# A change to a kernel

A Trainium2 kernel in Tile. Each change is traced through the code before it is run; then its result is given, and at the end why.

## The inputs

From the reference program:

~~~python
D_MODEL = 1024
BATCH = 1
SEQ = 256
DEPTH = 2
GRID_W = 64
CTX_LEN = 256
ROPE_BASE = 10000.0
N_MOD = 6
MLA_HEADS = 8
MLA_Q_RANK = 256
MLA_KV_RANK = 128
MLA_NOPE = 64
MLA_ROPE = 32
MLA_V = 64
MLA_SCALE = (MLA_NOPE + MLA_ROPE) ** -0.5
Q_BLOCK = 128
RET_HEADS = 8
RET_DK = 64
RET_DV = 64
RET_CHUNK = 128
DN_HEADS = 8
DN_DK = 128
DN_DV = 128
DN_CONV = 5
DN_CHUNK = 64
PEER_HEADS = 8
PEER_KEYS = 128
PEER_N = PEER_KEYS * PEER_KEYS
PEER_QDIM = 256
PEER_TOPK = 16
PEER_BLOCK = 128
DEEPNORM_ALPHA = (2 * DEPTH) ** 0.25
DEEPNORM_BETA = (8 * DEPTH) ** -0.25
N_EVEN = (DEPTH + 1) // 2
N_ODD = DEPTH // 2
AR_SIZES = (MLA_Q_RANK, MLA_KV_RANK, MLA_ROPE, RET_HEADS * RET_DK, RET_HEADS * RET_DK, RET_HEADS * RET_DV, RET_HEADS * RET_DV)
AR_IN = MLA_Q_RANK + MLA_KV_RANK + MLA_ROPE + 2 * RET_HEADS * RET_DK + 2 * RET_HEADS * RET_DV
AR_OUT = MLA_HEADS * MLA_V + RET_HEADS * RET_DV
DN_IN = 2 * DN_HEADS * DN_DK + 2 * DN_HEADS * DN_DV + 4 * DN_HEADS
~~~

The reference program's inputs, by name, type and shape:

~~~text
x: float32 [1, 256, 1024]
c: float32 [1, 1024]
ctx: float32 [1, 256, 1024]
c_ctx: float32 [1024]
ada_w: float32 [2, 1024, 6144]
ada_b: float32 [2, 6144]
ln1_g: float32 [2, 1024]
ln1_b: float32 [2, 1024]
ln2_g: float32 [2, 1024]
ln2_b: float32 [2, 1024]
ar_w_in: float32 [1, 1024, 2464]
mla_q_norm: float32 [1, 256]
mla_w_uq: float32 [1, 256, 768]
mla_kv_norm: float32 [1, 128]
mla_w_ukv: float32 [1, 128, 1024]
ret_gn_g: float32 [1, 512]
ar_w_out: float32 [1, 1024, 1024]
dn_w_in: float32 [1, 1024, 4128]
dn_conv: float32 [1, 5, 3072]
dn_a_log: float32 [1, 2, 8]
dn_dt_bias: float32 [1, 2, 8]
dn_norm_g: float32 [1, 128]
dn_w_out: float32 [1, 1024, 1024]
peer_w_q: float32 [2, 1024, 2048]
peer_k1: float32 [2, 8, 128, 128]
peer_k2: float32 [2, 8, 128, 128]
peer_u: float32 [2, 16384, 1024]
peer_v: float32 [2, 16384, 1024]
~~~

## The kernel

This version passes the check below. Parts that the changes do not touch are left out, as marked.

~~~python
import math
from contextlib import ExitStack
from itertools import chain, count, cycle
import numpy as np
import concourse.bass as bass
import concourse.tile as tile
from concourse import mybir
F32 = mybir.dt.float32
F32R = mybir.dt.float32r
F16 = mybir.dt.float16
I32 = mybir.dt.int32
U32 = mybir.dt.uint32
# ... lines 13 to 17 left out
P = 128
D = 1024
KD = D // P
T = 256
NTB = T // P
T2 = 2 * T
# ... lines 24 to 26 left out
NE = 128
# ... lines 28 to 31 left out
EARLY = 12, 24
# ... lines 33 to 35 left out
KLEAD = 14
STEPS = 0, 1, 1
ORDER = '30 32 20 22 24 26 34 00 02 36 04 06'
# ... lines 39 to 50 left out
def _consts():
# ... lines 52 to 100 left out
    c["own"] = (q[:, None] == np.arange(4)[None, :]).astype(np.float32)
# ... lines 102 to 104 left out
SMALL = {"ident": [P], "gt": [P], "le": [P], "lt": [P], "ge": [P], "own": [4], "par": [2], "nxt": [2, 4], "half": [2],
# ... lines 106 to 117 left out
def layout(i):
# ... lines 119 to 163 left out
    a["small"] = np.concatenate([a.pop(n).reshape(P, -1) for n in SMALL], 1)
    return a
def weave(*gens, until=None, steps=1):
    live = list(gens)
    while live:
        for g in list(live):
            if next(g, live) is live:
                live.remove(g)
        for _ in range(steps if until is not None else 0):
            next(until, None)
def pipe(gens, width, every=1):
    gens, live = list(gens), []
    for n in count():
        if not gens and not live:
            return
        if gens and len(live) < width and n % every == 0:
            live.append(gens.pop(0))
        for g in live[::-1]:
            if next(g, live) is live:
                live.remove(g)
            yield
# ... lines 185 to 187 left out
    def tile(self, *args, **kw):
        return next(self.pools).tile(*args, **kw)
# ... lines 190 to 193 left out
class Tags:
    def __init__(self, pool, **other):
        self.pool, self.other = pool, other
    def tile(self, shape, dtype, tag=None, **kw):
        pool, tag, bufs = self.other.get(tag, (self.pool, tag, kw.pop("bufs", None)))
        return pool.tile(shape, dtype, tag=tag, **{**kw, "bufs": bufs})
class Model:
# ... lines 201 to 204 left out
    def pool(self, es, name, bufs=1, space=None, side="left"):
        kw = {} if space is None else {"space": space}
        return es.enter_context(self.tc.tile_pool(name=name, bufs=bufs, side=side, reuse_waits="tile", **kw))
    def mm(self, out, l, r, start=True, stop=True):
        self.nc.tensor.matmul(out, l, r, start=start, stop=stop)
    def mm3(self, out, ls, rs, start, stop):
        m = self.mm
        m(out, ls[0], rs[0], start, False)
        m(out, ls[0], rs[1], False, False)
        m(out, ls[1], rs[0], False, stop)
    def split(self, pool, x, shape, tag, bufs=None, eng=None, hi_eng="act"):
# ... lines 216 to 230 left out
        self.c, at = {}, 0
# ... lines 232 to 252 left out
    def ada_first(self, pool, ps, xT):
# ... lines 254 to 257 left out
        for m in range(2):
            rows = pool.tile([2, D], F32, tag="adar", name=f"adar{m}", bufs=1)
            for h in range(2):
                g = 2 * m + h
                o = ps.tile([P, 512], F32, tag="ps", name=f"adap{g}")
                for k0 in range(0, KD, 4):
                    w = pool.tile([P, 4, 512], F32, tag="adaw", name=f"adaw{g}{k0}", bufs=3)
                    nc.sync.dma_start(w, self.a["ada_w"][g, :, k0:k0 + 4, :])
                    for k in range(4):
                        self.mm(o[:2, :], cc[:, k0 + k, :], w[:, k, :], k0 + k == 0, k0 + k == KD - 1)
                nc.scalar.copy(rows[:, h * 512:(h + 1) * 512], o[:2, :])
                nc.scalar.dma_start(xT[:, 2 * g:2 * g + 2, :], self.a["xT"][:, 2 * g:2 * g + 2, :])
            o = ps.tile([P, KD, 2], F32, tag="ps", name=f"adat{m}")
            for k in range(KD):
                self.mm(o[:, k, :], rows[:, k * P:(k + 1) * P], self.c["ident"][:2, :2])
# ... lines 273 to 294 left out
            o = ps.tile([P, 512], F32, tag="ps", name=f"adag{l}{m}{s}{h}")
# ... lines 296 to 299 left out
    def row_bcast(self, pool, out, col):
# ... lines 301 to 303 left out
        self.mm(out, g, self.c["ident"])
# ... lines 305 to 319 left out
    def norm_rows(self, pool, l, which, tag=None):
        rows = []
        for z in "gb":
            t = pool.tile([P, D], F32, name=f"l{z}{l}{which}", **({"tag": tag, "bufs": 2} if tag else {}))
            self.nc.gpsimd.dma_start(t, self.a[f"ln{which}_{z}"][l])
            rows.append(t)
        return rows
    def gates(self, pool, ps, l, which, streams):
        return {s: self.gate_row(pool, ps, l, 2 if which == 1 else 5, s) for s in streams}
    def norm(self, pool, x, ys, gate, z=None):
# ... lines 330 to 334 left out
        for h in range(2):
            sl = slice(h * 512, (h + 1) * 512)
            nc.vector.tensor_mul(t[:, sl], ys[h], gate[:, sl])
            if z is None:
# ... lines 339 to 344 left out
        rs = pool.tile([P, 2], F32, tag="lnrs", name=f"lnrs{n}", bufs=2)
        self.rstd(rs[:, :1], mv[:, 1:2], 1.0, "e5")
        nc.vector.scalar_tensor_tensor(rs[:, 1:], mv[:, 0:1], -1.0, rs[:, :1], ALU.mult, ALU.mult)
        nc.scalar.activation(x, t, AF.Identity, bias=rs[:, 1:], scale=rs[:, :1])
    def affine(self, eng, x, rows):
        eng.tensor_mul(x, x, rows[0])
        eng.tensor_add(x, x, rows[1])
    def modulate(self, pool, ps, l, m, x, s, hs, i0, ln):
        nc = self.nc
        sl = slice(i0 * P, (i0 + 2) * P)
# ... lines 355 to 362 left out
            o = ps.tile([P, 512], F32, tag="ps", name=f"xt{self.n}")
# ... lines 364 to 369 left out
    def norm_modulate(self, pool, ps, ln, mod, x, streams, ys, gates, hs, zs=None):
# ... lines 371 to 383 left out
    def mixer0(self, open_x, open_h):
        nc, a, c = self.nc, self.a, self.c
        es, eq, eh, ew, ep = (ExitStack() for _ in range(5))
        ps = self.pool(es, "m0ps", 8, PSUM, side="right")
        pcat = self.pool(es, "m0cat", 1, side="right")
        cat = [[pcat.tile([P, 4, T2], F32R, name=f"cat{n}{z}") for z in "hl"] for n in "ab"]
        def put(j, rows, x):
            hi, lo = cat[j // 4]
            nc.scalar.copy(hi[rows, j % 4, :], x)
            nc.vector.tensor_sub(lo[rows, j % 4, :], x, hi[rows, j % 4, :].bitcast(F32))
        pq = self.pool(eq, "m0q", 1)
        VM = pq.tile([P, 4, 512], F32, name="VM")
        rq = pq.tile([P, 4, T2], F32, name="rq")
        rk = pq.tile([P, 4, T2], F32, name="rk")
        rv = pq.tile([P, 4, 512], F32, name="rv")
        rg = pq.tile([P, 4, T2], F32, name="rg")
        kr = pq.tile([P, T2], F32, name="kr")
        ropeq = pq.tile([P, T2], F32, name="ropeq")
        cs = [pq.tile([P, 3, T2], F32R, name="cq" + z) for z in "hl"]
        ph = self.pool(eh, "m0h", 1)
        hh = ph.tile([P, KD, T2], F32R, name="h0h")
        hl = ph.tile([P, KD, T2], F32R, name="h0l")
# ... lines 406 to 412 left out
        with ExitStack() as e2:
            p = self.pool(e2, "m0ada", 1, side="right")
            xT = p.tile([P, KD, T2], F32, name="xT0")
            self.ada_first(p, ps, xT)
            ws = [weights(a["ar_in"][j], [P, KD, P], f"arw{j}") for j in range(3)]
            zs = [ps.tile([P, T2], F32, tag="ps", name=f"z{j}") for j in range(3)]
            for k in range(KD):
                for s in range(2):
                    sl = slice(s * T, (s + 1) * T)
# ... lines 422 to 429 left out
        ropek = p1.tile([P, T2], F32, name="ropek")
# ... lines 431 to 434 left out
        cq = p1.tile([P, 3, T2], F32, name="cq")
        def proj(j):
            ws = weights(a["ar_in"][j], [P, KD, P], f"arw{j}")
            o = ps.tile([P, T2], F32, tag="ps", name=f"z{j}")
# ... lines 439 to 441 left out
        def low():
            sqs = []
            for j in range(3):
                nc.scalar.copy(cq[:, j, :], zs[j])
                sq = p1.tile([P, T2], F32, tag="sq", name=f"sq{j}", bufs=3)
                nc.scalar.activation(sq, cq[:, j, :], AF.Square)
                sqs.append(sq)
            yield
            ss = ps.tile([P, 8], F32, tag="ps", name="cqss")
            for tb in range(4):
                sl = slice(tb * P, (tb + 1) * P)
                self.mm(ss[:, tb:tb + 1], sqs[0][:, sl], c["ones"][:, :1], True, False)
                self.mm(ss[:, tb:tb + 1], sqs[1][:, sl], c["ones"][:, :1], False, True)
                self.mm(ss[:, 4 + tb:5 + tb], sqs[2][:, sl], c["ones"][:, :1])
            v = p1.tile([P, 8], F32, name="cqv")
            nc.vector.tensor_scalar(v[:, :4], ss[:, :4], 1.0 / 256, 1e-6, ALU.mult, ALU.add)
            nc.vector.tensor_scalar(v[:, 4:], ss[:, 4:], 1.0 / 128, 1e-6, ALU.mult, ALU.add)
            r = p1.tile([P, 8], F32, name="cqr")
            nc.scalar.activation(r, v, AF.Sqrt)
            nc.vector.reciprocal(r, r)
            nc.vector.tensor_mul(v, v, r)
            nc.vector.tensor_mul(v, v, r)
            nc.vector.tensor_scalar(v, v, -0.5, 1.5, ALU.mult, ALU.add)
            nc.vector.tensor_mul(r, r, v)
            yield
            for b in range(2):
                o = ps.tile([P, T2], F32, tag="ps", name=f"cqb{b}")
                for tb in range(4):
                    self.row_bcast(p1, o[:, tb * P:(tb + 1) * P], r[:, b * 4 + tb:b * 4 + tb + 1])
                for i in ((0, 1), (2,))[b]:
                    g = qn[:, i:i + 1] if i < 2 else kvn
                    nc.vector.scalar_tensor_tensor(cq[:, i, :], cq[:, i, :], g, o, ALU.mult, ALU.mult)
                    nc.scalar.copy(cs[0][:, i, :], cq[:, i, :])
                    nc.vector.tensor_sub(cs[1][:, i, :], cq[:, i, :], cs[0][:, i, :].bitcast(F32))
            yield
            w = pw.tile([P, 512], F32, tag="w", name="uv", bufs=2)
            nc.sync.dma_start(w, a["uv"])
            ws = self.split(pw, w, [P, 512], "arw")
            yield
            for tb in range(4):
                o = ps.tile([P, 512], F32, tag="ps", name=f"vm{tb}")
                sl = slice(tb * P, (tb + 1) * P)
                self.mm3(o, (cs[0][:, 2, sl], cs[1][:, 2, sl]), ws, True, True)
                nc.scalar.copy(VM[:, tb, :], o)
        def key():
            o = proj(3)
            t1 = p1.tile([P, T2], F32, tag="sq", name="krt", bufs=3)
            nc.vector.tensor_mul(t1, o, ropek)
            t2 = p1.tile([P, T2], F32, tag="sq", name="krs", bufs=3)
            nc.scalar.copy(t2[64:P, :], t1[0:64, :])
            nc.vector.tensor_add(kr[64:P, :], t1[64:P, :], t2[64:P, :])
            yield
        def ret_proj(j):
            o = proj(j)
            if j >= 12:
                nc.scalar.activation(rg[:, j - 12, :], o, AF.Silu)
                yield
                return
            dst = (rq if j < 8 else rk)[:, (j - 4) % 4, :]
            nc.scalar.copy(dst, o)
            yield
            o = ps.tile([P, T], F32, tag="ps", name=f"zr{j}")
            self.mm(o, perm, dst[:, T:])
            t1 = p1.tile([P, T], F32, tag="rt", name=f"rt{j}", bufs=2)
            nc.vector.tensor_mul(t1, o, rsin)
            nc.vector.tensor_mul(dst[:, T:], dst[:, T:], rcos)
            nc.vector.tensor_add(dst[:, T:], dst[:, T:], t1)
        def ret_v():
            os = [ps.tile([P, 512], F32, tag="ps", name=f"rvp{tb}") for tb in range(4)]
            for k0 in range(0, KD, 2):
                ws = weights(a["ar_rv"][:, k0:k0 + 2, :], [P, 2, 512], f"rvw{k0}")
                for i in range(2):
                    k = k0 + i
                    for tb in range(4):
                        sl = slice(tb * P, (tb + 1) * P)
                        self.mm3(os[tb], (hh[:, k, sl], hl[:, k, sl]), (ws[0][:, i, :], ws[1][:, i, :]), k == 0, k == KD - 1)
                yield
            for tb in range(4):
                nc.scalar.copy(rv[:, tb, :], os[tb])
        with ExitStack() as e2:
            pa = self.pool(e2, "m0ada2", 1, side="right")
            self.silu_rows(pa)
            def units():
                for m in (2, 3, 4):
                    for k in range(KD):
                        self.ada_unit(pa, 0, m, k, (0, 1))
                        yield
            weave(low(), pipe([key()] + [ret_proj(j) for j in range(4, 16)], 2), units())
            weave(ret_v())
        ep.close()
        ew.close()
        eh.close()
        pr_ = self.pool(eq, "m0re", 3)
        blk = pr_.tile([P, P], F32, name="blk", bufs=1)
        nc.gpsimd.dma_start(blk, a["blk"])
# ... lines 537 to 542 stand in the diff
            nc.sync.dma_start(w[:, 2, :], a["uk"][:, h * P:(h + 1) * P])
            ws = self.split(p, w, [P, 3, P], "uqk")
            o = ps.tile([P, T2], F32, tag="ps", name=f"q{h}")
            for k in range(2):
                self.mm3(o, (ws[0][:, k, :], ws[1][:, k, :]), (cs[0][:, k, :], cs[1][:, k, :]), k == 0, k == 1)
            QT = p.tile([P, T2], F32, tag="QT", name=f"QT{h}")
            nc.vector.tensor_mul(QT, o, ropeq)
            o = ps.tile([P, T2], F32, tag="ps", name=f"k{h}")
            self.mm3(o, (ws[0][:, 2, :], ws[1][:, 2, :]), (cs[0][:, 2, :], cs[1][:, 2, :]), True, True)
            KT = p.tile([P, T2], F32, tag="KT", name=f"KT{h}")
            nc.scalar.copy(KT[0:64, :], o[0:64, :])
            nc.vector.tensor_copy(KT[64:P, :], kr[64:P, :])
            yield
            prs = []
            for s in range(2):
                nk = T * (s + 1)
                pr = p.tile([P, 2, nk], F32, tag=f"pr{s}", name=f"pr{s}{h}")
                mx = p.tile([P, 2], F32, tag="mx", name=f"mx{s}{h}", bufs=6)
                sm = p.tile([P, 2], F32, tag="sm", name=f"sm{s}{h}", bufs=6)
                os = []
                for qb in range(2):
                    q0 = s * T + qb * P
                    if s or not qb:
                        o = ps.tile([P, 512], F32, tag="ps", name=f"s{s}{h}{qb}")
                    o1 = o if s else o[:, qb * T:(qb + 1) * T]
                    self.mm(o1, QT[:, q0:q0 + P], KT[:, :nk])
                    os.append(o1)
                if s:
                    for qb in range(2):
                        nc.vector.reduce_max(mx[:, qb:qb + 1], os[qb], AX.X)
                else:
                    nc.vector.reduce_max(mx, o.rearrange("p (q k) -> p q k", q=2), AX.X)
                nc.vector.tensor_scalar_mul(mx, mx, -MLA_SCALE)
                for qb in range(2):
                    nc.scalar.activation(pr[:, qb, :], os[qb], AF.Exp, bias=mx[:, qb:qb + 1], scale=MLA_SCALE, accum_out=sm[:, qb:qb + 1])
                nc.vector.reciprocal(sm, sm)
                nc.vector.tensor_mul(pr, pr, sm.unsqueeze(2).broadcast_to([P, 2, nk]))
                prs.append(pr)
# ... lines 581 to 587 stand in the diff
                        for qb in range(2):
                            nc.tensor.transpose(o[:, i, qb * P:(qb + 1) * P], prs[s][:, qb, (kb + i) * P:(kb + i + 1) * P], c["ident"])
# ... lines 590 to 631 stand in the diff
            o = ps.tile([P, T2], F32, tag="ps", name=f"gm{hp}")
            self.mm(o, blk, of)
            nc.vector.tensor_sub(of, of, o)
            sq = p.tile([P, T2], F32, tag="gsq", name=f"gsq{hp}", bufs=2)
            nc.scalar.activation(sq, of, AF.Square)
            yield
            o = ps.tile([P, 8], F32, tag="ps", name=f"gv{hp}")
            for tb in range(4):
                self.mm(o[:, 2 * tb:2 * tb + 2], sq[:, tb * P:(tb + 1) * P], half)
            r = p.tile([P, 4, 2], F32, tag="gr", name=f"gr{hp}", bufs=2)
            self.rstd(r, o.rearrange("p (b z) -> p b z", z=2), 1.0 / 64, "e5")
            yield
            o = ps.tile([P, T2], F32, tag="ps", name=f"gb{hp}")
            for tb in range(4):
                g = p.tile([P, 2, 64], F32, tag="gbc", name=f"gbc{hp}{tb}")
                nc.vector.tensor_copy(g, r[:, tb, :].unsqueeze(2).broadcast_to([P, 2, 64]))
                self.mm(o[:, tb * P:(tb + 1) * P], g.rearrange("p z d -> p (z d)"), c["ident"])
            nc.vector.tensor_mul(of, of, o)
            nc.vector.scalar_tensor_tensor(of, of, gng[:, hp:hp + 1], rg[:, hp, :], ALU.mult, ALU.mult)
            put(4 + hp, slice(0, P), of)
        rest = pipe([retain(hp) for hp in range(4)], 2)
        weave(pipe([attend(h) for h in range(NH)], 3), until=rest)
        ea.close()
        with ExitStack() as e2:
            p = self.pool(e2, "m0o", 1, side="right")
            w = []
            for k in range(KD):
                r = p.tile([P, D], F32, tag="woutr", name=f"woutr{k}", bufs=3)
                nc.sync.dma_start(r, a["ar_out"][:, k, :])
                w.append(self.split(p, r, [P, D], f"wout{k}", eng=nc.gpsimd if k % 3 == 2 else nc.vector))
                next(rest, None)
            weave(rest)
            eq.close()
            x = open_x()
            p = self.pool(e2, "m0n", 1, side="right")
            def y(tb):
                sl = slice(tb * P, (tb + 1) * P)
                ys = []
                for h in range(2):
                    hs = slice(h * 512, (h + 1) * 512)
                    o = ps.tile([P, 512], F32, tag="ps", name=f"y{tb}{h}")
                    for k in range(KD):
                        cc = cat[k // 4]
                        self.mm3(o, (cc[0][:, k % 4, sl], cc[1][:, k % 4, sl]), (w[k][0][:, hs], w[k][1][:, hs]), k == 0, k == KD - 1)
                    ys.append(o)
                return ys
            rows = self.gates(p, ps, 0, 1, (0, 1))
            h = open_h()
            self.norm_modulate(p, ps, (0, 1), (0, 3), x, (0, 1), y, rows, h)
        es.close()
        return x, h
    def query(self, l, j, u, pool, eng):
        w = pool.tile([P, KD, P], F32, tag="ur", name="wq" + u, bufs=2)
        self.nc.sync.dma_start(w, self.a["p_wq"][l, j])
        return self.split(pool, w, [P, KD, P], "us", bufs=BUFS[l], eng=eng)
    def route(self, l, hs, parts, ps, first, pd, early, rows=None):
        nc, a, c = self.nc, self.a, self.c
        nb = sum(len(tbs) for tbs in parts)
        spread_tbs = [tb for tbs in parts for tb in tbs if rows is None or tb != rows.tb]
        wd = self.dram.tile([len(spread_tbs) * P // WG, P, NE, WG], F32, name=f"W{l}")
        es = ExitStack()
        p = self.pool(es, "rt", 1, side="right")
        V = p.tile([P, nb, NH, 2, TOPK], F32, name=f"V{l}")
        I = p.tile([P, nb, NH, 2, TOPK], U32, name=f"I{l}")
        SC = p.tile([P, nb, NH, TOPK], F32, name=f"SC{l}")
        J = p.tile([P, nb, NH, TOPK], U32, name=f"J{l}")
        p = self.pool(es, "rtw", 2, side="right")
        eq_ = ExitStack()
        pq = self.pool(eq_, "rtq", 2)
        kT = pq.tile([P, 16, P], F32, name=f"kT{l}", bufs=1)
        nc.sync.dma_start(kT, a["p_k"][l])
        def top16(pool, vals, v, i, n, nm):
            w = pool.tile([P, n], F32, tag=f"tw{n}", name="tw" + nm, bufs=2)
            nc.vector.max(v[:, 0:8], vals)
            nc.vector.max_index(i[:, 0:8], v[:, 0:8], vals)
            nc.vector.match_replace(w, v[:, 0:8], vals, -3.0e38)
            nc.vector.max(v[:, 8:16], w)
            nc.vector.max_index(i[:, 8:16], v[:, 8:16], w)
        rects = ((0, 1, 16, 0), (1, 3, 8, 16), (4, 4, 4, 40), (8, 8, 1, 56))
        def project(part, j):
            tbs = parts[part]
            n, N = len(tbs), len(tbs) * P
            ts = slice(tbs[0] * P, tbs[0] * P + N)
            u = f"{l}{part}{j}"
            ws = first[j] if part == 0 and j < len(first) else self.query(l, j, u, pd, nc.gpsimd)
            o = ps.tile([P, 512], F32, tag="ps", name="pq" + u)
            for k in range(KD):
                self.mm3(o[:, :N], (ws[0][:, k, :], ws[1][:, k, :]), (hs[0][:, k, ts], hs[1][:, k, ts]), k == 0, k == KD - 1)
            q = pq.tile([P, N], F32, tag="q", name="pqs" + u)
            nc.scalar.copy(q, o[:, :N])
            yield
            o = ps.tile([P, 512], F32, tag="ps", name="sc" + u)
            for i in range(n):
                self.mm(o[:, i * P:(i + 1) * P], q[:, i * P:(i + 1) * P], kT[:, j, :])
            S = scores[part, j] = pq.tile([P, N], F32, tag="S", name="S" + u, bufs=SB)
            nc.scalar.copy(S, o[:, :N])
        def top(part, j):
            tbs = parts[part]
            n = len(tbs)
            t0 = slice(tbs[0], tbs[0] + n)
            u = f"{l}{part}{j}"
            S = scores.pop((part, j))
            h = j // 2
            for i, tb in enumerate(tbs):
# ... lines 736 to 738 left out
            if j % 2:
                cand = pq.tile([P, n, 64], F32, tag="cand", name="cand" + u)
                for r0, nr, nl, at in rects:
                    nc.vector.tensor_tensor(cand[:, :, at:at + nr * nl].rearrange("p b (r c) -> p b r c", r=nr), V[:, t0, h, 0, r0:r0 + nr].unsqueeze(3).broadcast_to([P, n, nr, nl]), V[:, t0, h, 1, :nl].unsqueeze(2).broadcast_to([P, n, nr, nl]), ALU.add)
# ... lines 743 to 745 left out
        def choose(part):
            pr = pipe([project(part, j) for j in range(16)], 2)
# ... lines 748 to 751 left out
            while True:
                ends = [next(g, pr) is pr for g in (pr, tp)]
# ... lines 754 to 759 left out
        def decode(part):
# ... lines 761 to 763 left out
            t0, u = slice(tbs[0], tbs[0] + n), f"{l}{part}"
# ... lines 765 to 790 left out
            If = p.tile([P, n, NH, 2, TOPK], F16, tag="If", bufs=min(2, len(parts)), name="If" + u)
# ... lines 792 to 811 left out
            tr = ps.tile([P, 512], F32, tag="ps", name="tr" + t)
# ... lines 813 to 820 left out
        def spread(tb, HA):
            t = f"{l}{tb}"
            for gi in range(P // OH):
# ... lines 824 to 838 left out
                for q4 in range(OH // 4):
                    o = ps.tile([P, 512], F32, tag="ps", name=f"wp{t}{gi}{q4}")
                    for i4 in range(4):
                        x = q4 * 4 + i4
                        for z in range(2):
                            self.mm(o[:, i4 * P:(i4 + 1) * P], O[:, 1, x, :], A[:, z, x, :], z == 0, z == 1)
# ... lines 845 to 850 left out
        for part, tbs in enumerate(parts):
# ... lines 852 to 862 left out
            for i, tb in enumerate(tbs):
                if i + 1 < len(tbs):
                    slots(tbs[i + 1])
                elif rows is not None:
                    rows.choose(gates[rows.tb][0], [place(rows.tb, n) for n in range(2)], hs, ps)
# ... lines 868 to 871 left out
    class Rows:
# ... lines 873 to 879 left out
        def choose(self, g, ii, hs, ps):
# ... lines 881 to 884 left out
            ts = slice(self.tb * P, (self.tb + 1) * P)
            for h in range(2):
                o = ps.tile([P, 512], F32, tag="ps", name=f"rowt{h}")
                for i in range(4):
                    for z in range(2):
                        self.m.mm(o[:, i * P:(i + 1) * P], hs[z][:, 4 * h + i, ts].bitcast(F32), c["ident"], z == 0, z == 1)
                nc.scalar.copy(self.h[:, h * 512:(h + 1) * 512], o)
        def steps(self, pool):
            m, nc = self.m, self.m.nc
            tabs = m.a["p_ur"], m.a["p_v"][0].rearrange("n p d -> (n p) d")
            rows = {}
            def gather(z, s):
                if 0 <= s < P:
                    t = rows[z, s] = pool.tile([P, D], F32, tag="row" + "uv"[z], name=f"row{'uv'[z]}{s}", bufs=RING[z])
# ... lines 899 to 901 left out
            for s in range(P + LAG):
                if s < P:
                    u = rows.pop((0, s))
# ... lines 905 to 909 left out
                if s % 4 == 1 and 5 <= s < P + 4:
                    q = slice(s - 5, s - 1)
                    nc.vector.tensor_mul(self.g[:, q], self.g[:, q], self.act[:, q])
                v = s - LAG
                if v >= 0:
                    nc.vector.scalar_tensor_tensor(self.y, rows.pop((1, v)), self.g[:, v:v + 1], self.y, ALU.mult, ALU.add)
                yield
    class Dense:
# ... lines 918 to 924 left out
        def act(self, c, ps, tag, early=True):
# ... lines 926 to 937 left out
        def run(self, wd, done, pool, psa, psv, fill, sums=None, ready=None):
# ... lines 939 to 942 left out
            def weighted(c):
# ... lines 944 to 950 left out
                g = self.g.pop(c)
# ... lines 952 to 957 left out
            def products(c0, group, tb):
                os = []
                for h in range(2):
                    sl, hl = slice(tb * P, (tb + 1) * P), slice(h * 512, (h + 1) * 512)
                    if sums is not None:
# ... lines 963 to 967 left out
                    for i, (gs, vs) in enumerate(group):
                        first = i == 0 and (sums is not None or c0 == 0)
                        last = i + 1 == len(group) and (sums is not None or c0 + i == NE - 1)
                        m.mm3(o, (gs[0][:, sl], gs[1][:, sl]), (vs[0][:, hl], vs[1][:, hl]), first, last)
                    os.append(o)
                return os
            todo = None
            for c0 in [*range(0, NE - 2 * G, G), NE - 2 * G]:
# ... lines 976 to 981 left out
                for c in range(c0, c0 + G if c0 < NE - 2 * G else NE):
                    group.append(weighted(c))
                for tb in range(nb if todo else 0):
                    os = products(*todo, tb)
                    for h in range(2 if sums is not None else 0):
                        s = sums[:, tb, h * 512:(h + 1) * 512]
                        if todo[0] == 0:
                            nc.vector.tensor_copy(s, os[h])
                        else:
                            nc.vector.tensor_add(s, s, os[h])
# ... lines 992 to 995 left out
    def deltanet(self, hs, next_h, open_x, ahead, xt):
# ... lines 997 to 999 left out
        ps, psr = self.pool(es, "m1ps", 5, PSUM, side=side), self.pool(es, "m1pr", 3, PSUM, side=side)
        both = Both(ps, psr, ps, ps, psr, ps, psr, ps)
# ... lines 1002 to 1007 left out
        kT = p.tile([P, NH, T2], F32, name="kT")
# ... lines 1009 to 1018 left out
        def gates(pw, pv):
# ... lines 1020 to 1026 left out
            o = ps.tile([P, 512], F32, tag="ps", name="abp")
# ... lines 1028 to 1032 left out
            o = ps.tile([P, 4, 32], F32, tag="ps", name="abt")
# ... lines 1034 to 1056 left out
            for n, (mf, mb) in (("negc", ("le", "ge")), ("sfx", ("gt", "lt")), ("tot", ("ones", "ones"))):
                o = ps.tile([P, 512], F32, tag="ps", name="ds" + n)
                ov = o[:, :64].rearrange("p (b u) -> p b u", b=4)
                for d, m in enumerate((mf, mb)):
                    self.mm(ov[:, :, d * 8:d * 8 + 8], c[m], sm["g"][:, :, d * 8:d * 8 + 8])
# ... lines 1062 to 1064 left out
        def heads(kind, h0, pool, bufs, ps):
# ... lines 1066 to 1068 left out
            N = T2 - t0
# ... lines 1070 to 1072 left out
            for i in range(2):
                j = kind * 8 + h0 + i
                ws = weights(a["dn_in"][j], f"{j}")
                o = ps.tile([P, 512], F32, tag="ps", name=f"dz{j}")
                step = T if kind == 1 and h0 < 4 else N
                for s in range(0, N, step):
                    sl = slice(t0 + s, t0 + s + step)
# ... lines 1080 to 1107 left out
                    o = ps.tile([P, 4, P], F32, tag="ps", name=f"dtr{n}{i}")
# ... lines 1109 to 1116 left out
            o = ps.tile([P, 512], F32, tag="ps", name="dss" + n)
            for i in range(2):
                for tb in range(nb):
                    self.mm(o[:, i * nb + tb:i * nb + tb + 1], sq[:, i, tb * P:(tb + 1) * P], c["ones"][:, :1])
# ... lines 1121 to 1125 left out
                o = ps.tile([P, 512], F32, tag="ps", name=f"qb{n}{i}")
# ... lines 1127 to 1133 left out
        def decay(pool, tg, h0, d, n, tag, bufs):
            mr, ml = (("le", "gt"), ("ge", "lt"))[d]
            u = slice(d * 8 + h0, d * 8 + h0 + 4)
            rg = pool.tile([P, 4, P], F32, tag="rg", name="rg" + n, bufs=2)
            (nc.vector if "r" in JP else nc.gpsimd).tensor_tensor(rg, c[mr].unsqueeze(1).broadcast_to([P, 4, P]), sm["g"][:, tg, u].unsqueeze(2).broadcast_to([P, 4, P]), ALU.mult)
            o = ps.tile([P, 512], F32, tag="ps", name="gd" + n)
            self.mm(o, c[ml], rg.rearrange("p u i -> p (u i)"))
# ... lines 1141 to 1148 left out
        def inv_rows(I, h0):
            while not known.issuperset(range(h0, h0 + 4)):
                yield
            for tg in range(4):
                tsl = slice(tg * P, (tg + 1) * P)
                es4 = [decay(pr, tg, h0, d, f"{tg}{h0}{d}", "E", 2)[0] for d in range(2)]
                yield
                kk = ps.tile([P, 4, P], F32, tag="ps", name=f"kk{tg}{h0}")
                for i in range(4):
                    self.mm(kk[:, i, :], kT[:, h0 + i, tsl], kT[:, h0 + i, tsl])
# ... lines 1159 to 1164 left out
                for b in range(4):
                    sl = slice(b * 32, b * 32 + 32)
# ... lines 1167 to 1189 left out
        def inv_join(I, h0, tg, d):
# ... lines 1191 to 1194 left out
            u = slice(u0, u0 + 4)
            n = f"{h0}{tg}{d}"
            def ji(b, w):
                j, i = slice(b, b + w), slice(b + w, b + 2 * w)
# ... lines 1199 to 1204 left out
            spread(X[:, tg, u, :], TX.unsqueeze(2).broadcast_to([P, 4, 4, 32]), c["own"], nc.gpsimd if "X" in JP else nc.vector)
# ... lines 1206 to 1209 left out
            o = ps.tile([P, 4, 32], F32, tag="ps", name="y" + n)
            for q in range(4):
                self.mm(o[:, q, :], O[:, q, :], TD[:, q, :])
            nc.scalar.copy(Y, o)
            yield
            o = ps.tile([P, 4, P], F32, tag="ps", name="x" + n)
            o2 = ps.tile([P, 4, 32], F32, tag="ps", name="t" + n)
            for q in range(4):
                self.mm(o2[:, q, :], X[:, tg, u0 + q, :], Y[:, q, :])
                self.mm(o[:32, q, :], Y[:, q, :], X[:, tg, u0 + q, :])
            for b in (0, 64):
                j, i = ji(b, 32)
                cc = slice(32, 64) if d else slice(0, 32)
# ... lines 1223 to 1227 left out
            o = ps.tile([P, 4, 64], F32, tag="ps", name="yy" + n)
            for q in range(4):
                self.mm(o[i, q, :], BT[j, q, i], TC[j, q, :])
            nc.scalar.copy(Y[i], o[i])
            yield
            o = ps.tile([P, 4, 64], F32, tag="ps", name="xx" + n)
            for q in range(4):
                self.mm(o[j, q, :], Y[i, q, :], X[i, tg, u0 + q, i])
            nc.scalar.mul(X[j, tg, u, i], o[j], -1.0)
        def joins(I, h0):
            return pipe([inv_join(I, h0, tg, d) for tg in range(4) for d in range(2)], 6)
# ... lines 1239 to 1241 left out
        for I, h0 in ((IA, 0), (IB, 4)):
            I.BT = pi.tile([P, 4, 8, P], F32, name=f"BT{h0}")
        IA.X = XA
        with ExitStack() as er:
            pr = self.pool(er, "dnr", 1, side=side)
            rest = after(KLEAD, pipe([heads(int(o[0]), int(o[1]), pv, 3, psr) for o in ORDER.split()], 3, 2))
            with ExitStack() as ek:
                pk = self.pool(ek, "dnk", 1)
                weave(pipe([heads(1, h0, pk, 4, both) for h0 in range(0, NH, 2)], 4, 2), gates(pk, pv), inv_rows(IA, 0), until=rest)
            weave(inv_rows(IB, 4), until=rest, steps=STEPS[0])
        pi = self.pool(ei, "dns", 1, side=side)
        for z, I in enumerate((IA, IB)):
            I.work = [pi.tile([P, 32, 32], F32, tag="sv", name=f"{n}{z}", bufs=6) for n in ("L", "Tt", "tm")]
        weave(inv_solve(IA, 0, nc.vector), until=rest, steps=STEPS[1])
        pj = self.pool(ei, "dnj", 1, side=side)
        weave(inv_solve(IB, 1, SOLVE(nc)), joins(IA, 0), until=rest, steps=STEPS[2])
        weave(rest)
        ew.close()
        ps = both
# ... lines 1261 to 1265 left out
        def queries(tb, h0):
            tg = 2 + tb
            es4 = []
            for d in range(2):
                n = f"q{tb}{h0}{d}"
                u = slice(d * 8 + h0, d * 8 + h0 + 4)
                E, rg = decay(px, tg, h0, d, n, "E", 3)
                es4.append(E)
                o = ps.tile([P, 512], F32, tag="ps", name="gr" + n)
                self.mm(o, c["ones"], rg.rearrange("p u i -> p (u i)"))
# ... lines 1276 to 1278 left out
            qk = ps.tile([P, 4, P], F32, tag="ps", name=f"qk{tb}{h0}")
            for i in range(4):
                self.mm(qk[:, i, :], kT[:, h0 + i, tg * P:(tg + 1) * P], qT[:, h0 + i, tb * P:(tb + 1) * P])
            for d in range(2):
                u = slice(d * 8 + h0, d * 8 + h0 + 4)
                nc.vector.tensor_mul(AT[:, tb, u, :], qk, es4[d])
            yield
        def recur(s, d, h0):
            for step in range(NTB):
                tb = step if d == 0 else NTB - 1 - step
                tg = 2 * s + tb
                tsl = slice(tg * P, (tg + 1) * P)
                u0 = d * 8 + h0
                u = slice(u0, u0 + 4)
                n = f"{s}{step}{d}{h0}"
                zero = s == 0 and step == 0
                last = s == 1 and step == NTB - 1
                if not last:
                    o = ps.tile([P, 4, P], F32, tag="ps", name="kt" + n)
# ... lines 1298 to 1305 left out
                else:
                    o = ps.tile([P, 4, P], F32, tag="ps", name="ks" + n)
                    for q in range(4):
                        self.mm(o[:, q, :], kT[:, h0 + q, tsl], S[:, u0 + q, :])
# ... lines 1310 to 1313 left out
                o = ps.tile([P, 4, P], F32, tag="ps", name="tr" + n)
                for q in range(4):
                    self.mm(o[:, q, :], (IB if h0 else IA).X[:, tg, d * 4 + q, :], R[:, q, :])
# ... lines 1317 to 1319 left out
                if not last:
                    so = ps.tile([P, 4, P], F32, tag="ps", name="s" + n)
                    for q in range(4):
                        self.mm(so[:, q, :], kd[:, q, :], vn[:, q, :])
                if s:
                    o = ps.tile([P, 4, P], F32, tag="ps", name="o" + n)
                    for q in range(4):
                        self.mm(o[:, q, :], S[:, u0 + q, :], QD[:, tb, u0 + q, :], True, False)
                        self.mm(o[:, q, :], vn[:, q, :], AT[:, tb, u0 + q, :], False, True)
                    osl = slice(tb * P, (tb + 1) * P)
# ... lines 1330 to 1335 left out
                elif not last:
# ... lines 1337 to 1346 left out
        weave(*[recur(0, d, 4) for d in range(2)], pipe([queries(tb, h0) for h0 in (0, 4) for tb in range(NTB)], 2))
# ... lines 1348 to 1353 left out
        rows = self.norm_rows(pn, 0, 2)
        for i in range(2):
            self.affine(nc.gpsimd, xl[:, i, :], rows)
# ... lines 1357 to 1362 left out
        def gated(h):
# ... lines 1364 to 1366 left out
            o = ps.tile([P, 4], F32, tag="ps", name=f"oss{h}")
            for i in range(4):
                self.mm(o[:, i:i + 1], sq[:, i, :], c["ones"][:, :1])
# ... lines 1370 to 1372 left out
            o = ps.tile([P, 512], F32, tag="ps", name=f"orb{h}")
# ... lines 1374 to 1380 left out
            for k in (h, h + 1):
# ... lines 1382 to 1384 left out
                for tb in range(NTB):
                    for hf in range(2):
                        if k == 0:
                            ys.append(ps.tile([P, 512], F32, tag="ps", name=f"yo{tb}{hf}"))
                        sl, hl = slice(tb * P, (tb + 1) * P), slice(hf * 512, (hf + 1) * 512)
                        self.mm3(ys[tb * 2 + hf], (yh[:, k, sl], yl[:, k, sl]), (ws[0][:, hl], ws[1][:, hl]), k == 0, k == KD - 1)
        self.dbg("oT", oT)
        weave(pipe([gated(h) for h in range(0, NH, 2)], 3))
# ... lines 1393 to 1397 left out
def build(nc, tc, a, out, dbg=None, upto="all"):
    es = ExitStack()
    with es:
# ... lines 1401 to 1404 left out
        def open_x():
            t = m.pool(es, "x").tile([P, 4, D], F32, name="x")
            nc.sync.dma_start(t, a["x"])
            xs.append(t)
# ... lines 1409 to 1415 left out
        pools0, pools1, first = [], [], []
        def ahead(l, pools):
            pools.append(m.pool(e2, f"dense{l}", 1))
            first[:] = [m.query(l, j, f"{l}0{j}", pools[0], nc.vector) for j in range(2)]
        def first_h():
            h = pair(m.pool(eh, "hp0", 1), T2, "hp0")
# ... lines 1422 to 1426 left out
        ep, ps = phase("r0ps")
        ROW = 3
        rows = m.Rows(m, ROW, m.pool(ed, "rows", 1, side="right"))
        dense = m.Dense(m, 0, h, 3, *pools0, EARLY[0])
        wd = m.route(0, h, ((0, 1, 2, 3),), ps, first, dense.p, lambda: dense.early(e2, ps), rows)
# ... lines 1432 to 1435 left out
        steps = rows.steps(m.pool(ed, "rowring", 1, side="right"))
        ea = ExitStack()
        pa = m.pool(ea, "ada1", 1, side="right")
        units = [(0, 5, k, (0, 1)) for k in range(KD)] + [(1, mm, k, (0, 1) if mm < 2 else (1,)) for mm in range(6) for k in range(KD)]
        fill = {}
        for i, u in enumerate(units):
            fill.setdefault(12 + 2 * i, []).append(lambda u=u: m.ada_unit(pa, *u))
        kept = {}
        def affine():
            rows = m.norm_rows(pa, 0, 1, "adat")
            for t in x[:4]:
                m.affine(nc.gpsimd, t, rows)
# ... lines 1448 to 1453 left out
        for i in range(P + LAG):
            fill.setdefault(8 + i * 112 // (P + LAG), []).append(lambda: next(steps))
        last = dense.run(wd, EARLY[0], *pools, fill)
        def ys(tb):
            return [rows.y[:, i * 512:(i + 1) * 512] for i in range(2)] if tb == ROW else last(tb)
# ... lines 1459 to 1471 left out
        with ed:
            ep, ps = phase("r1ps")
            dense = m.Dense(m, 1, h, 2, *pools1, EARLY[1])
            wd = m.route(1, h, ((0, 1),), ps, first, dense.p, lambda: dense.early(e2, ps))
# ... lines 1476 to 1480 left out
            rows = m.norm_rows(pn, 1, 2)
            gates = m.gates(pn, psm, 1, 2, (1,))
            def affine():
                rows = m.norm_rows(pn, 1, 1)
                for t in x[2:4]:
                    m.affine(nc.gpsimd, t, rows)
            last = dense.run(wd, EARLY[1], *pools, {2: [affine]})
            for tb in range(2):
                m.norm(pn, x[2 + tb], last(tb), gates[1])
                for h, eng in enumerate((nc.vector, nc.gpsimd)):
                    hs = slice(h * 512, (h + 1) * 512)
                    m.affine(eng, x[2 + tb][:, hs], [r[:, hs] for r in rows])
# ... lines 1493 to 1505 left out
~~~

## The check

Each version is built for the chip and then run in the instruction-level simulator with its race detector on. The run must end, and the outputs must be finite and agree with the reference within bounds. A version can fail by a data race, a semaphore race, a deadlock, NaN or inf, wrong values, a read of memory that it has not written, or a refusal by the build. The simulator fills memory that was never written with NaN and refuses most reads of bytes that still belong to an earlier tile. Tile gives a tile its slot at its first write; tiles of one tag take their slots in the order in which the code first writes them, while other ready work may be reordered; a deadlock over slots is found when the kernel is built.

## Change 1, to the kernel above

~~~diff
--- before.py
+++ after.py
@@ -537,6 +537,7 @@
         half, gng = c["half"], c["gn_g"]
         ea = ExitStack()
         p = self.pool(ea, "m0at", 3)
+        first = []
         def attend(h):
             w = p.tile([P, 3, P], F32, tag="uqk", name=f"uqk{h}")
             nc.sync.dma_start(w[:, :2, :], a["uq"][:, :, h * P:(h + 1) * P])
@@ -581,7 +582,7 @@
                 yield
             pTs = []
             for s in range(2):
-                pT = p.tile([P, 2 * (s + 1), T], F32, tag=f"pT{s}", name=f"pT{s}{h}")
+                pT = p.tile([P, 2 * (s + 1), T], F32, tag=f"pT{s}", name=f"pT{s}{h}", bufs=4)
                 for kb in range(0, 2 * (s + 1), 2):
                     o = ps.tile([P, 2, T], F32, tag="ps", name=f"pt{s}{h}{kb}")
                     for i in range(2):
@@ -590,42 +591,49 @@
                     nc.scalar.copy(pT[:, kb:kb + 2, :], o)
                 pTs.append(pT)
                 yield
-            r0 = (h % 2) * 64
-            rows = slice(r0, r0 + 64)
+            if h % 2 == 0:
+                first.append(pTs)
+                return
+            both = (first.pop(0), pTs)
             o = ps.tile([P, T2], F32, tag="ps", name=f"oa{h}")
             for s in range(2):
                 nk = 2 * (s + 1)
                 for kb in range(nk):
-                    self.mm(o[rows, s * T:(s + 1) * T], VM[:, kb, h * 64:(h + 1) * 64], pTs[s][:, kb, :], kb == 0, kb == nk - 1)
-            put(h // 2, rows, o[rows])
+                    for z in range(2):
+                        self.mm(o[z * 64:z * 64 + 64, s * T:(s + 1) * T], VM[:, kb, (h - 1 + z) * 64:(h + z) * 64], both[z][s][:, kb, :], kb == 0, kb == nk - 1)
+            put(h // 2, slice(0, P), o)
             yield
         def retain(hp):
             p = pr_
-            oo = None
+            dec = []
             for z in range(2):
                 h = 2 * hp + z
                 ds = p.tile([P, 2, T], F32, tag="ds", name=f"ds{h}", bufs=2)
                 nc.sync.dma_start(ds, a["dself"][h])
                 dc = p.tile([P, 2, T], F32, tag="dc", name=f"dc{h}", bufs=2)
                 nc.sync.dma_start(dc, a["dctx"][h])
-                rows = slice(z * 64, z * 64 + 64)
-                sds = []
-                for s, b0, dec in ((0, 0, ds), (1, 0, dc), (1, 2, ds)):
-                    o = ps.tile([P, 2, T], F32, tag="ps", name=f"rs{h}{s}{b0}")
-                    for sb in range(2):
-                        k0 = (b0 + sb) * P
-                        self.mm(o[:, sb, :], rk[rows, hp, k0:k0 + P], rq[rows, hp, s * T:(s + 1) * T])
-                    sd = p.tile([P, 2, T], F32, tag="sd", name=f"sd{h}{s}{b0}", bufs=6)
-                    nc.vector.tensor_mul(sd, o, dec)
-                    sds.append((s, b0, sd))
-                    yield
-                if oo is None:
-                    oo = ps.tile([P, T2], F32, tag="ps", name=f"or{hp}")
-                for s, b0, sd in sds:
-                    for sb in range(2):
+                dec.append((ds, dc))
+            rows = [slice(z * 64, z * 64 + 64) for z in range(2)]
+            sds = []
+            for s, b0, own in ((0, 0, 0), (1, 0, 1), (1, 2, 0)):
+                os = [ps.tile([P, 2, T], F32, tag="ps", name=f"rs{hp}{z}{s}{b0}") for z in range(2)]
+                for sb in range(2):
+                    k0 = (b0 + sb) * P
+                    for z in range(2):
+                        self.mm(os[z][:, sb, :], rk[rows[z], hp, k0:k0 + P], rq[rows[z], hp, s * T:(s + 1) * T])
+                for z in range(2):
+                    sd = p.tile([P, 2, T], F32, tag="sd", name=f"sd{hp}{z}{s}{b0}", bufs=10)
+                    nc.vector.tensor_mul(sd, os[z], dec[z][own])
+                    sds.append((s, b0, z, sd))
+                yield
+            oo = ps.tile([P, T2], F32, tag="ps", name=f"or{hp}")
+            for i in range(0, 6, 2):
+                for sb in range(2):
+                    for s, b0, z, sd in sds[i:i + 2]:
+                        h = 2 * hp + z
                         first, last = sb == 0 and b0 == 0, sb == 1 and (s == 0 or b0 == 2)
-                        self.mm(oo[rows, s * T:(s + 1) * T], rv[:, b0 + sb, h * 64:(h + 1) * 64], sd[:, sb, :], first, last)
-                yield
+                        self.mm(oo[rows[z], s * T:(s + 1) * T], rv[:, b0 + sb, h * 64:(h + 1) * 64], sd[:, sb, :], first, last)
+            yield
             of = p.tile([P, T2], F32, tag="of", name=f"of{hp}", bufs=2)
             nc.scalar.copy(of, oo)
             yield
~~~

### Trace

1. The hunks, in order.
 - `first = []` is added in `mixer0`: a Python list only.
 - `pT0`/`pT1` go from the pool's 3 slots to `bufs=4` (2 KiB and 4 KiB per partition each).
 - The tail of `attend`: an even head stores `pTs` and returns. An odd head pops it and writes both halves of `oa{h}` (one "ps" tile), then calls `put` over all 128 partitions.
 - `retain`: both `ds` and both `dc` tiles of a head pair are loaded first, on tags "ds" and "dc", still `bufs=2`. Scores of both heads go to two "ps" tiles per trip. "sd" goes from 6 to 10 slots. The products into `or{hp}` come after all six `sd`.

2. Does `first.pop(0)` meet an empty list, or the wrong head? The outer pipe has width 3 and steps `live[::-1]`. Head 0 starts in round 0 and takes one step per round: the yield after KT, two in the score loop, two in the pT loop, so its sixth step is in round 5 and appends. Head 1 starts in round 1 and pops in round 6. Head 2 appends in round 7. Head 3 starts in round 6, when head 0's place is free, and pops in round 11. Head 4 starts in round 8 and appends in 13; head 5 pops in 14. Head 6 starts in round 13 and appends in 18; head 7 pops in 19. Each pop finds its own partner. The name in `retain`, `first, last = ...`, is local to that function, so it does not touch the list.

3. Do four pT slots suffice? The fifth tile of a tag is head 4's, written in rounds 11 to 12. Head 0's tiles have their last reads in head 1's step of round 6, earlier in the code. The wait points backwards and closes.

4. Attend's product: for h=1, z=0 the `VM` columns are `(h - 1 + z) * 64:(h + z) * 64` = 0:64 into partitions 0:64, and z=1 gives 64:128 into 64:128. `put(0, slice(0, P), o)` copies both at once. The old code put head 0 in rows 0:64 of the same column block, so the layout agrees. The z=0 and z=1 groups are open at once in one bank, but in quadrants 0-1 and 2-3. The Trainium skill's PSUM page says that a starting matmul clears bits over the bank only in the quadrants it writes, and that groups in different quadrants are independent. The s=1 start clears bits left by s=0 only after that group's last product, and data is not cleared. Values hold.

5. Retain's scores: z=0 reads partitions 0:64, z=1 partitions 64:128, so these are different row tiles. Would they write one bank together? `os[z]` are two live tiles of a PSUM pool, each a 2 KiB bank, so the row tiles write different banks. In the products the contraction is over 128 partitions and the outputs are `oo[rows[z], ...]`, distinct column tiles of one bank, which that page permits. For i=0 the pair is s=0, b0=0: `first` at sb=0, `last` at sb=1. For i=2 and i=4 the pair is s=1 with b0=0 then 2: first at b0=0, sb=0; last at b0=2, sb=1. The accumulation order is right.

6. Slots of "sd" by trips. `rest` has width 2 and also steps newest first. Call the generators R0 and R1.
 - Round 0: R0 writes sd 1-2.
 - Round 1: R1 is added and steps first, writing sd 3-4; then R0 writes 5-6.
 - Round 2: R1 writes 7-8, R0 writes 9-10.
 - Round 3: R1 writes 11-12, then R0 runs its products.
 Tile 11 needs the slot of tile 1, whose readers come later in the code. Is that alone a cycle? The `or0` products are on another tag and need only R0's six `sd` and a "ps" slot. R1's third score pair holds two of eight "ps" slots, and attend's tiles are released by attend's own work. The products may go ahead of the blocked multiply. On this tag alone it can resolve.

7. Slots of "ds". R0 at round 0 runs `for z in range(2)` to the end before any score, so ds0 and ds1 take both slots of `bufs=2`. R1 in round 1 asks for ds2 and ds3. When are ds0 and ds1 given back? The loop is `for s, b0, own in ((0, 0, 0), (1, 0, 1), (1, 2, 0))`, with `dec[z][own]`; own=0 is `ds`. So ds0 and ds1 are read in trip 0 and again in trip 2, which is R0's step of round 2 and writes sd 9 and 10. The "dc" slots are read only in trip 1, R0's step in round 1, after R1's request in the code.

8. Who must go before whom? R1's first multiply is `nc.vector.tensor_mul(sd, os[z], dec[z][own])` with own=0: it writes sd 3 and reads ds2. The load of ds2 needs a slot freed by R0's trip 2 multiplies, which are the first writes of sd 9 and 10. Tiles of one tag are first written in code order, so sd 9 may not be written before sd 3. Hence:
 - sd 3 waits for ds2's data;
 - ds2 waits for ds0 to be released;
 - ds0's release waits for the write of sd 9;
 - sd 9 waits its turn behind sd 3.
 This is a closed cycle. The free places among the ten "sd" slots do not help, since the order, not the count, holds sd 9 back.

9. Could the stepping order undo it? If R0 stepped before R1 in round 1, R0 would be only at trip 1, and trip 2 would still come after R1's first multiply. In the old code each generator held one `ds` at a time: R0's head 0 and R1's head 2 took the two slots, and head 1's load came in round 4, after head 0's last read in round 2. That arrangement needed two slots; the new one needs four while the generators overlap.

10. Remaining: pT grows by 2+4 KiB, and sd by four tiles of 2 KiB, 14 KiB per partition in all. The other pools are partly left out, so the total cannot be formed; a refusal for space stays possible. New operands are legal: PSUM is read by ScalarE and VectorE only, and each multiply takes one PSUM input.

11. Weighing: the arithmetic, pairing and bank use hold. The "ds" tag at two slots with four tiles wanted, coupled to the ordered "sd" tag, gives a cycle that other ready work cannot break, met at the first overlap of R0 and R1. Space is unproved. The forecast is a deadlock over slots, found when the kernel is built.

Verdict before the run: it deadlocks (chance of passing: 17 in 100).

### Result

The version deadlocked.

~~~text
DeadlockException: Deadlock detected!
Tile ds2_1279 (needed by I-1280, InstDMACopy from kernel.py::612) is waiting for a slot of tag 'ds' of pool 'm0re' (bufs=2); all of that tag's slots are held by ds0_1238, ds1_1242.
Tile dc2_1281 (needed by I-1282, InstDMACopy from kernel.py::614) is waiting for a slot of tag 'dc' of pool 'm0re' (bufs=2); all of that tag's slots are held by dc0_1240, dc1_1244.
Tile uqkh60_1981 (needed by I-1983, InstActivation from kernel.py::221) is waiting for a slot of tag 'uqkh' of pool 'm0at' (bufs=3); all of that tag's slots are held by uqkh57_1561, uqkh58_1707, uqkh59_1767.
Tile KT3_1578 (needed by I-1580, InstTensorCopy from kernel.py::555) is waiting for a slot of tag 'KT' of pool 'm0at' (bufs=3); all of that tag's slots are held by KT0_1235, KT1_1276, KT2_1339.
Tile s100_1377 (needed by I-1378, InstMatmult from kernel.py::209) is waiting for a slot of tag 'ps' of pool 'm0ps' (bufs=8); all of that tag's slots are held by rs0010_1309, rs0012_1364, rs0110_1310, rs0112_1365, rs1000_1287, rs1010_1342, rs1100_1288, rs1110_1343.
If the tiles on a line above must be live at the same time, raise bufs= for their tag or give some of them another tag.
  line 1510, in kernel: with tile.TileContext(nc) as tc:
~~~

## Trying a fix

Steps 7 and 8 found it: ds2 waits while ds0 and ds1 hold tag ds (bufs=2). The eight held rs tiles, and the waits of s100, KT3 and uqkh60, follow from it. Freeing ds before the next generator starts needs no extra slots.

~~~diff
--- before.py
+++ after.py
@@ -606,15 +606,14 @@
         def retain(hp):
             p = pr_
-            dec = []
-            for z in range(2):
-                h = 2 * hp + z
-                ds = p.tile([P, 2, T], F32, tag="ds", name=f"ds{h}", bufs=2)
-                nc.sync.dma_start(ds, a["dself"][h])
-                dc = p.tile([P, 2, T], F32, tag="dc", name=f"dc{h}", bufs=2)
-                nc.sync.dma_start(dc, a["dctx"][h])
-                dec.append((ds, dc))
             rows = [slice(z * 64, z * 64 + 64) for z in range(2)]
             sds = []
-            for s, b0, own in ((0, 0, 0), (1, 0, 1), (1, 2, 0)):
+            for s, b0, own in ((0, 0, 0), (1, 2, 0), (1, 0, 1)):
+                if b0 == 0:
+                    dec = []
+                    for z in range(2):
+                        h = 2 * hp + z
+                        d = p.tile([P, 2, T], F32, tag=("ds", "dc")[own], name=f"{('ds', 'dc')[own]}{h}", bufs=2)
+                        nc.sync.dma_start(d, a[("dself", "dctx")[own]][h])
+                        dec.append(d)
                 os = [ps.tile([P, 2, T], F32, tag="ps", name=f"rs{hp}{z}{s}{b0}") for z in range(2)]
                 for sb in range(2):
@@ -624,9 +623,10 @@
                 for z in range(2):
                     sd = p.tile([P, 2, T], F32, tag="sd", name=f"sd{hp}{z}{s}{b0}", bufs=10)
-                    nc.vector.tensor_mul(sd, os[z], dec[z][own])
+                    nc.vector.tensor_mul(sd, os[z], dec[z])
                     sds.append((s, b0, z, sd))
-                yield
+                if s:
+                    yield
             oo = ps.tile([P, T2], F32, tag="ps", name=f"or{hp}")
-            for i in range(0, 6, 2):
+            for i in (0, 4, 2):
                 for sb in range(2):
                     for s, b0, z, sd in sds[i:i + 2]:
~~~

Both ds trips now share one step, so ds0 and ds1 have their last readers before ds2 is requested; dc is loaded, read and finished within its own step. The product order (0, 4, 2) keeps the first and last flags right. Tiles 11 and 12 of sd still wait for the or0 products, which can run ahead. Space does not grow beyond change 1, but its total remains unproved and is the main risk. Chance of passing: 77 in 100.

The patched version passed the check.

The run confirms that the deadlock over slots is gone with `bufs=2` kept for both tags; the patched version was not run on a chip. The patch cures the fault. It gives up the `yield` between the two `ds` trips, so one step writes four "ps" tiles, and the early requests for `dc`. The hunks ran only together, so none is proven alone. The space doubt is settled: it builds.

## Why change 1 failed

The check's rule that tiles of one tag are first written in code order decides the case: it holds R0's last reads of `ds` behind R1's first multiplies. The message has no line for `sd`; that link comes from the code and the rule. Before the change each generator held one head's `ds` at a time, so two slots served two generators.

On a chip. The build stops while the instructions are being ordered, so no program exists and nothing reaches a chip.

The trace in hindsight. The forecast was right. Step 8 decided it, by joining the two `ds` slots to the write order of `sd`; step 7 supplied the last reads.

Step 10's doubt about space, which rested partly on left-out pools, is settled: the patched version has the same tile sizes and slot counts and builds.

To carry over. When interleaved generators share the slots of a tag, list the first writes of each tag in code order and check that the instruction with a holder's last read is not held, directly or through other tiles, behind a write that waits for that holder's slot. Where the generators yield between a tile's load and its last read matters as well as the number of slots.
